# A change to a kernel

A Trainium2 kernel in Tile. Each change is traced through the code before it is run; then its result is given, and at the end why.

## The inputs

From the reference program:

~~~python
D_MODEL = 1024
BATCH = 1
SEQ = 256
DEPTH = 2
N_A_LAYERS = DEPTH // 2
N_B_LAYERS = DEPTH - N_A_LAYERS
D_FF = 4 * D_MODEL
NORM_EPS = 1e-6
CHUNK = 128
SGU_WIDTH = D_MODEL
SGU_GROUPS = 8
SGU_GROUP_DIM = SGU_WIDTH // SGU_GROUPS
N_HEADS = 16
N_KV_HEADS = 4
HEADS_PER_GROUP = N_HEADS // N_KV_HEADS
HEAD_DIM = D_MODEL // N_HEADS
CMP_BLOCK = 32
CMP_STRIDE = 16
CMP_HIDDEN = 4 * HEAD_DIM
SEL_BLOCK = 64
N_SELECT = 16
WINDOW = 512
Q_BLOCK = 16
N_BRANCH = 3
FORCE_SCORE = 1e4
kernel_name = 'yoco_gmlp_nsa_hybrid'
_drawn_inputs = setup_inputs
def setup_inputs(seed: int = 0) -> dict:
    key = jax.random.key(seed)
    ks = jax.random.split(key, 32)
    f32 = jnp.float32
    D = D_MODEL
    n = lambda k, shape, s: jax.random.normal(k, shape, f32) * s
    HD = N_HEADS * HEAD_DIM
    return {
        'x': n(ks[0], (BATCH, SEQ, D), 1.0),
        'c': n(ks[1], (BATCH, D), 1.0),
        'ada_w': n(ks[2], (DEPTH, D, 6 * D), D ** -0.5),
        'ada_b': n(ks[3], (DEPTH, 6 * D), 0.05),
        'norm_g': 1.0 + n(ks[4], (DEPTH, 4, D), 0.1),
        'a_w_in': n(ks[5], (N_A_LAYERS, D, 2 * SGU_WIDTH), D ** -0.5),
        'a_ln_g': 1.0 + n(ks[6], (N_A_LAYERS, SGU_WIDTH), 0.1),
        'a_ln_b': n(ks[7], (N_A_LAYERS, SGU_WIDTH), 0.05),
        'a_w_s': n(ks[8], (N_A_LAYERS, SGU_GROUPS, CHUNK, CHUNK), CHUNK ** -0.5),
        'a_b_s': 1.0 + n(ks[9], (N_A_LAYERS, SGU_GROUPS, CHUNK), 0.1),
        'a_w_out': n(ks[10], (N_A_LAYERS, SGU_WIDTH, D), SGU_WIDTH ** -0.5),
        'kv_ada_w': n(ks[11], (D, 2 * D), D ** -0.5),
        'kv_ada_b': n(ks[12], (2 * D,), 0.05),
        'kv_norm_g': 1.0 + n(ks[13], (D,), 0.1),
        'kv_w': n(ks[14], (D, 2 * N_BRANCH * N_KV_HEADS * HEAD_DIM), D ** -0.5),
        'cmp_pos': n(ks[15], (2, CMP_BLOCK, HEAD_DIM), 0.5),
        'cmp_w1': n(ks[16], (2, CMP_BLOCK * HEAD_DIM, CMP_HIDDEN), (CMP_BLOCK * HEAD_DIM) ** -0.5),
        'cmp_b1': n(ks[17], (2, CMP_HIDDEN), 0.05),
        'cmp_w2': n(ks[18], (2, CMP_HIDDEN, HEAD_DIM), CMP_HIDDEN ** -0.5),
        'cmp_b2': n(ks[19], (2, HEAD_DIM), 0.05),
        'b_w_in': n(ks[20], (N_B_LAYERS, D, HD + N_BRANCH * N_HEADS), D ** -0.5),
        'b_w_out': n(ks[21], (N_B_LAYERS, HD, D), HD ** -0.5),
        'ff_w_in': n(ks[22], (DEPTH, D, D_FF), D ** -0.5),
        'ff_w_out': n(ks[23], (DEPTH, D_FF, D), D_FF ** -0.5),
    }
def setup_inputs(seed=0):
    import zlib
    import numpy as np
    out = dict(_drawn_inputs(seed))
    spreads = {}
    factors = {'a_ln_b': 3.981, 'cmp_b1': 6.759, 'cmp_b2': 3.673}
    for name, (base, spread) in spreads.items():
        noise = np.random.default_rng([zlib.crc32(name.encode()), seed]).standard_normal(out[name].shape)
        drawn = base * np.exp(spread * noise) if base else spread * noise
        out[name] = __import__('jax').numpy.asarray(drawn.astype(out[name].dtype))
    for name, factor in factors.items():
        out[name] = (out[name] * factor).astype(out[name].dtype)
    return out
~~~

## The kernel

This version passes the check below. Parts that the changes do not touch are left out, as marked.

~~~python
from contextlib import ExitStack, contextmanager
import concourse.bass as bass
import concourse.tile as tile
from concourse import mybir
from concourse.masks import make_identity
from concourse._compat import with_exitstack
F32 = mybir.dt.float32
F32R = mybir.dt.float32r
AF = mybir.ActivationFunctionType
ALU = mybir.AluOpType
AX = mybir.AxisListType
PSUM = bass.MemoryType.PSUM
P = 128
D = 1024
KB = D // P
T = 256
FF = 4096
EPS = 1e-6
NEG = -1e30
RING = 7
LAG = (5, 7, 5, 7)
MORE = 5
ADA_PE = {"sh10", "sc10", "g10", "sh20", "g11", "sh21", "sc21"}
HOLD = (7, 2)
HF = 1
HNAMES = ('ff', 'kv')
RA = (8, 1)
LA = (6, 3)
SETUP = ((2, 1), (3, 0), (2, 2))
SHUN = ('kv_0', 'kv_512', 'kv_1024', 'ain')
CB = 1
ALT = {"bout_7"}
INA = ()
RAW = 6
SY = [(0, g, 2) for g in range(4)] + [(1, g, h) for g in range(3) for h in (1, 3)]
OC = 0
MP = ()
MS = 0
PRI = 1000
RATES = (1.5, 0.6, 0.9, 0.3)
@with_exitstack
def trunk(ctx: ExitStack, tc: tile.TileContext, x, c, ada_w, ada_b, norm_g, a_w_in, a_ln_g, a_ln_b,
          a_w_s, a_b_s, a_w_out, kv_ada_w, kv_ada_b, kv_norm_g, kv_w, cmp_pos, cmp_w1, cmp_b1,
          cmp_w2, cmp_b2, b_w_in, b_w_out, ff_w_in, ff_w_out, out):
    nc = tc.nc
    cp = ctx.enter_context(tc.tile_pool(name="cp", bufs=1))
    rawp = ctx.enter_context(tc.tile_pool(name="rawp", bufs=RAW))
    wp = ctx.enter_context(tc.tile_pool(name="wp", bufs=RING))
    hp = ctx.enter_context(tc.tile_pool(name="hp", bufs=2))
    accp = ctx.enter_context(tc.tile_pool(name="accp", bufs=1))
    tp = ctx.enter_context(tc.tile_pool(name="tp", bufs=4))
    rp = ctx.enter_context(tc.tile_pool(name="rp", bufs=3))
    gp = ctx.enter_context(tc.tile_pool(name="gp", bufs=2))
    sp = ctx.enter_context(tc.tile_pool(name="sp", bufs=14))
    psY = ctx.enter_context(tc.tile_pool(name="psY", bufs=4, space=PSUM))
    psA = ctx.enter_context(tc.tile_pool(name="psA", bufs=2, space=PSUM))
    psT = ctx.enter_context(tc.tile_pool(name="psT", bufs=2, space=PSUM))
    def tmp(name, dt=F32, shape=(P, D)):
        return tp.tile(list(shape), dt, tag="tmp", name=name)
    def pt_tile(name, dt=F32):
        return psT.tile([P, 512], dt, tag="t", name=name)
    def y_tile(name):
        return psY.tile([P, 512], F32, tag="y", name=name)
    def half(hf):
        return slice(hf * 512, hf * 512 + 512)
    def blocks(ap):
        return ap.rearrange("p (k q) -> p k q", q=P)
    xs = [cp.tile([P, D], F32, tag=f"x{ck}", name=f"x{ck}") for ck in range(2)]
    rows = tmp("rows", shape=(P, 2, P))
    crow = rp.tile([KB, P], F32, tag="r", name="crow")
    nc.scalar.dma_start(crow, c.rearrange("b (k p) -> (b k) p", p=P))
    ident = cp.tile([P, P], F32, tag="ident", name="ident")
    make_identity(nc, ident)
    identr = cp.tile([P, P], F32R, tag="identr", name="identr")
    nc.vector.tensor_copy(identr, ident)
    ones = cp.tile([P, P], F32, tag="ones", name="ones")
    nc.gpsimd.memset(ones, 1.0)
    mhalf = cp.tile([P, 1], F32, tag="mhalf", name="mhalf")
    nc.gpsimd.memset(mhalf, -0.5)
    sel = cp.tile([P, 2, P], F32, tag="sel", name="sel")
# ... lines 81 to 83 left out
    maskn = cp.tile([P, 2, P], F32R, tag="maskn", name="maskn")
# ... lines 85 to 89 left out
    cval = cp.tile([P, 2, 16], F32, tag="cval", name="cval")
    cneg = cp.tile([P, 2, 16], F32, tag="cneg", name="cneg")
    nc.gpsimd.memset(cval, 1.0)
    nc.gpsimd.memset(cneg, 0.0)
    for t_, fill in ((cval, 0.0), (cneg, NEG)):
        nc.gpsimd.affine_select(out=t_, in_=t_, compare_op=ALU.is_ge, fill=fill, base=-31,
                                pattern=[[P, 2], [-16, 16]], channel_multiplier=1)
    pt = pt_tile("pt_c")
    nc.tensor.transpose(pt[:, 0:KB], crow, ident[:KB, :KB])
    ccol = cp.tile([P, KB], F32, tag="ccol", name="ccol")
    nc.vector.tensor_copy(ccol, pt[:, 0:KB])
    cact = cp.tile([P, KB], F32, tag="cact", name="cact")
    first = nc.scalar.activation(cact, ccol, AF.Exp, scale=-1.0)
    nc.vector.tensor_scalar(cact, cact, 1.0, None, ALU.add)
    nc.vector.reciprocal(cact, cact)
    nc.vector.tensor_tensor(cact, cact, ccol, ALU.mult)
    cact32 = cp.tile([P, KB, 32], F32, tag="cact32", name="cact32")
    nc.vector.tensor_copy(cact32, cact[:, :, None].to_broadcast([P, KB, 32]))
    def behind(ins, prev):
        tc.add_manual_dep(ins.ins, prev.ins.name,
                          mybir.DependencyInfo(mybir.DependencyClass.NoSync, mybir.DependencyReason.DATA),
                          reason="critical chain first")
    def load_rows():
        behind(nc.scalar.dma_start(rows[0:64, 0, :], norm_g.rearrange("l j (k p) -> (l j k) p", p=P)), first)
        behind(nc.scalar.dma_start(rows[64:72, 0, :], kv_norm_g.rearrange("(k p) -> k p", p=P)), first)
        behind(nc.scalar.dma_start(rows[72:80, 0, :], a_b_s.rearrange("l g t -> (l g) t")), first)
        behind(nc.scalar.dma_start(rows[80:112, 0, :], cmp_pos.rearrange("j (o q) d -> (j o) (q d)", q=2)), first)
        behind(nc.scalar.dma_start(rows[0:96, 1, :], ada_b.rearrange("l (k p) -> (l k) p", p=P)), first)
        behind(nc.scalar.dma_start(rows[96:112, 1, :], kv_ada_b.rearrange("(k p) -> k p", p=P)), first)
    cols = cp.tile([P, 112], F32, tag="cols", name="cols")
    bcols = cp.tile([P, 112], F32, tag="bcols", name="bcols")
    def turn_rows():
        pt = pt_tile("pt_rows")
        nc.tensor.transpose(pt[:, 0:112], rows[:112, 0, :], ident[:112, :112])
        nc.tensor.transpose(pt[:, 128:240], rows[:112, 1, :], ident[:112, :112])
        nc.vector.tensor_copy(cols, pt[:, 0:112])
        nc.vector.tensor_copy(bcols, pt[:, 128:240])
    def ngcol(i):
        return cols[:, i * 8:(i + 1) * 8]
    bscol = cols[:, 72:80]
    poscol = cols[:, 80:112]
    modcol = {}
    modrow = {}
    modhalf = {}
    def ada_vec(key, w_ap, b_ap, bcol, kind, ng, on_pe):
        def raw_tile(kb):
            raw = rawp.tile([P, D], F32, tag="raw", name=f"aw_{key}_{kb}")
            nc.sync.dma_start(raw, w_ap[kb * P:(kb + 1) * P, :])
            return raw
        if on_pe:
            pv = y_tile(f"pv_{key}")
            if kind == "row":
                ngq = rp.tile([P, 512], F32, tag="r", name=f"ngq_{key}")
                nc.gpsimd.memset(ngq, 0.0)
                for q in range(2):
                    nc.sync.dma_start(ngq[64 * q:64 * q + 64:32, :], ng.rearrange("(h n) -> h n", h=2))
                br = tmp(f"br_{key}")
                nc.sync.dma_start(br[0:1, :], b_ap)
                for hf in range(2):
                    nc.tensor.matmul(pv[32 * hf:32 * hf + 32, :], ones[0:1, 0:32], br[0:1, half(hf)],
                                     start=True, stop=False)
            for kb in range(KB):
                raw = raw_tile(kb)
                for hf in range(2):
                    q = 32 * (2 * (kb % 2) + hf)
                    nc.tensor.matmul(pv[q:q + 32, :], cact32[:, kb, :], raw[:, half(hf)],
                                     start=(kb == 1 or (kb == 0 and kind != "row")), stop=(kb >= KB - 2))
                yield
            rb = rp.tile([P, 512], F32, tag="r", name=f"rb_{key}")
            if kind == "row":
                nc.vector.tensor_tensor(rb, pv, ngq, ALU.mult)
            else:
                nc.scalar.activation(rb, pv, AF.Copy)
        else:
            acc = accp.tile([P, D], F32, tag="acc", name=f"acc_{key}")
            if kind == "row":
                nc.gpsimd.memset(acc, 0.0)
                nc.sync.dma_start(acc[0:1, :], b_ap)
            for kb in range(KB):
                raw = raw_tile(kb)
                cs = cact[:, kb:kb + 1]
                if kb == 0 and kind != "row":
                    nc.vector.tensor_scalar(acc, raw, cs, None, ALU.mult)
                else:
                    nc.vector.scalar_tensor_tensor(acc, raw, cs, acc, ALU.mult, ALU.add)
                yield
        if kind == "row":
            def finish():
                if not on_pe:
                    ngb = tmp(f"ngb_{key}")
                    nc.sync.dma_start(ngb, ng.partition_broadcast(P))
                g = gp.tile([P, D], F32, tag="g", name=f"g_{key}")
                for hf in range(2):
                    pg = pt_tile(f"pg_{key}_{hf}")
                    if on_pe:
                        nc.tensor.matmul(pg, sel[:, hf, :], rb, start=True, stop=True)
                        nc.scalar.activation(g[:, half(hf)], pg, AF.Copy)
                    else:
                        nc.tensor.matmul(pg, ones, acc[:, half(hf)], start=True, stop=True)
                        nc.vector.tensor_tensor(g[:, half(hf)], pg, ngb[:, half(hf)], ALU.mult)
                return g
            modrow[key] = finish()
        else:
            col = cp.tile([P, KB], F32, tag=f"col_{key}", name=f"col_{key}")
            if on_pe:
                pc = pt_tile(f"pc_{key}")
                for j in range(4):
                    nc.tensor.transpose(pc[:, j * P:(j + 1) * P], rb[:, j * P:(j + 1) * P], ident)
                nc.vector.tensor_reduce(col.rearrange("p (h j) -> p h j", h=2),
                                        pc.rearrange("p (j a h r) -> p h j a r", j=4, a=2, h=2)[:, :, :, :, 0],
                                        AX.X, ALU.add)
            else:
                for hf in range(2):
                    pc = pt_tile(f"pc_{key}_{hf}")
                    for j in range(4):
                        kb = hf * 4 + j
                        nc.tensor.transpose(pc[:, j * P:(j + 1) * P], acc[:, kb * P:(kb + 1) * P], ident)
                    nc.vector.tensor_reduce(col[:, hf * 4:hf * 4 + 4], blocks(pc), AX.X, ALU.add)
            nc.vector.tensor_tensor(col, col, bcols[:, bcol:bcol + 8], ALU.add)
            if ng is not None:
                nc.vector.scalar_tensor_tensor(col, col, 1.0, ng, ALU.add, ALU.mult)
            modcol[key] = col
        yield
    def ada_half(key, w_ap, bcol, ng, hf):
        pv = y_tile(f"pv_{key}_{hf}")
        for s in range(4):
            raw = rawp.tile([P, 2, 512], F32, tag="raw", name=f"aw_{key}_{hf}_{s}")
            nc.sync.dma_start(raw, w_ap[s * 2 * P:(s + 1) * 2 * P, half(hf)].rearrange("(k p) n -> p k n", p=P))
            for j in range(2):
                kb = 2 * s + j
                q = 32 * (kb % 4)
                nc.tensor.matmul(pv[q:q + 32, :], cact32[:, kb, :], raw[:, j, :], start=(kb < 4), stop=(kb >= 4))
            yield
        rb = rp.tile([P, 512], F32, tag="r", name=f"rb_{key}_{hf}")
        nc.scalar.activation(rb, pv, AF.Copy)
        if key not in modhalf:
            modhalf[key] = (cp.tile([P, KB], F32, tag=f"col_{key}", name=f"col_{key}"), set())
        col = modhalf[key][0][:, hf * 4:hf * 4 + 4]
        pc = pt_tile(f"pc_{key}_{hf}")
        for j in range(4):
            nc.tensor.transpose(pc[:, j * P:(j + 1) * P], rb[:, j * P:(j + 1) * P], ident)
        nc.vector.tensor_reduce(col, pc.rearrange("p (j a r) -> p j a r", j=4, a=4)[:, :, :, 0], AX.X, ALU.add)
        nc.vector.tensor_tensor(col, col, bcols[:, bcol + hf * 4:bcol + hf * 4 + 4], ALU.add)
        if ng is not None:
            nc.vector.scalar_tensor_tensor(col, col, 1.0, ng[:, hf * 4:hf * 4 + 4], ALU.add, ALU.mult)
        modhalf[key][1].add(hf)
        modcol[key] = modhalf[key][0]
        yield
    def ada_layer(l, idx, name, kind, ng, on_pe):
        return ada_vec(f"{name}{l}", ada_w[l, :, idx * D:(idx + 1) * D], ada_b[l:l + 1, idx * D:(idx + 1) * D],
                       l * 48 + idx * 8, kind, ng, on_pe)
    bg = [
        ada_half("sh10", ada_w[0, :, 0:D], 0, None, 0),
        ada_half("sc10", ada_w[0, :, D:2 * D], 8, ngcol(0), 0),
        ada_half("sh10", ada_w[0, :, 0:D], 0, None, 1),
        ada_half("sc10", ada_w[0, :, D:2 * D], 8, ngcol(0), 1),
        ada_layer(0, 2, "g1", "row", norm_g[0, 1, :], "g10" in ADA_PE),
        ada_layer(0, 3, "sh2", "col", None, "sh20" in ADA_PE),
        ada_layer(0, 4, "sc2", "col", ngcol(2), "sc20" in ADA_PE),
        ada_layer(0, 5, "g2", "row", norm_g[0, 3, :], "g20" in ADA_PE),
        ada_vec("kvsh", kv_ada_w[:, 0:D], None, 96, "col", None, "kvsh" in ADA_PE),
        ada_vec("kvsc", kv_ada_w[:, D:2 * D], None, 104, "col", ngcol(8), "kvsc" in ADA_PE),
        ada_layer(1, 0, "sh1", "col", None, "sh11" in ADA_PE),
        ada_layer(1, 1, "sc1", "col", ngcol(4), "sc11" in ADA_PE),
        ada_layer(1, 2, "g1", "row", norm_g[1, 1, :], "g11" in ADA_PE),
        ada_layer(1, 3, "sh2", "col", None, "sh21" in ADA_PE),
        ada_layer(1, 4, "sc2", "col", ngcol(6), "sc21" in ADA_PE),
        ada_layer(1, 5, "g2", "row", norm_g[1, 3, :], "g21" in ADA_PE),
    ]
    starts = [0] * 7 + [1] * 5 + [2] * 3 + [3]
    phase = [0]
    def bg_step():
        while bg and starts[-len(bg)] <= phase[0]:
            try:
                next(bg[0])
                return
            except StopIteration:
                bg.pop(0)
    def need(*keys):
        while any(k not in modcol and k not in modrow for k in keys):
            bg_step()
    def need_half(hf, *keys):
        while any(k not in modhalf or hf not in modhalf[k][1] for k in keys):
            bg_step()
    def gate_row(key):
        need(key)
        return modrow[key]
    wcache = {}
    spare = []
    wmore = []
    held = []
    wcount = [0]
    def open_more(i):
        cm = tc.tile_pool(name=f"wp{i}", bufs=MORE)
        wmore.extend([cm.__enter__(), cm])
    def close_more():
        wmore[1].__exit__(None, None, None)
        wmore.clear()
    def weight(key, dst_src):
        if key in wcache:
            return wcache.pop(key)
        raw = rawp.tile([P, D], F32, tag="raw", name=f"w_{key}")
        n = dst_src(raw)
        pool = wp
        if wmore and key.rsplit("_", 1)[0] not in SHUN:
            wcount[0] += 1
            if wcount[0] * MORE % (RING + MORE) < MORE:
                pool = wmore[0]
        if key in ALT:
            hi = accp.tile([P, D], F32R, tag="acc", name=f"wh_{key}")
            lo = rawp.tile([P, D], F32R, tag="raw", name=f"wl_{key}")
        elif spare and key in INA:
            hi = spare[0].tile([P, D], F32R, tag="hi", name=f"wh_{key}", bufs=2)
            lo = spare[0].tile([P, D], F32R, tag="lo", name=f"wl_{key}", bufs=2)
        else:
            hi = pool.tile([P, D], F32R, tag="hi", name=f"wh_{key}")
            lo = pool.tile([P, D], F32R, tag="lo", name=f"wl_{key}")
        i1 = nc.scalar.activation(hi[:, :n], raw[:, :n], AF.Copy)
        i2 = nc.vector.tensor_tensor(lo[:, :n], raw[:, :n], hi[:, :n].bitcast(F32), ALU.subtract)
        if held:
            held[0] -= 1
# ... lines 311 to 316 left out
        return hi, lo
    def w512(key, w_ap, s, n0):
        def load(raw):
            nc.sync.dma_start(raw.rearrange("p (k n) -> p k n", k=2),
                              w_ap[s * 2 * P:(s + 1) * 2 * P, n0:n0 + 512].rearrange("(k p) n -> p k n", p=P))
            return D
        return weight(key, load)
    def w1024(key, w_ap, kb):
        def load(raw):
            nc.sync.dma_start(raw, w_ap[kb * P:(kb + 1) * P, :])
            return D
        return weight(key, load)
    def mm3(ps, hh, hl, wh, wl, start, stop):
        nc.tensor.matmul(ps, hh, wh, start=start, stop=False)
        nc.tensor.matmul(ps, hh, wl, start=False, stop=False)
        nc.tensor.matmul(ps, hl, wh, start=False, stop=stop)
    def split_out(hi, lo, src):
        return (nc.scalar.activation(hi, src, AF.Copy),
                nc.vector.tensor_tensor(lo, src, hi.bitcast(F32), ALU.subtract))
    @contextmanager
    def urgent(on):
        if on and PRI:
            with tc.high_priority(offset=PRI):
                yield
        else:
            yield
    def small(name, n=1):
        return sp.tile([P, 16], F32, tag="small", name=name)[:, :n]
    def rms_rstd(srcs, name):
        v = small(f"ms_{name}", 2)
        for hf in range(2):
            junk = rp.tile([P, 512], F32, tag="r", name=f"junk_{name}_{hf}")
            nc.scalar.activation(junk, srcs[hf], AF.Square, scale=1.0 / 32.0, accum_out=v[:, hf:hf + 1])
        rs = small(f"rs_{name}")
        nc.gpsimd.tensor_scalar(rs, v[:, 0:1], v[:, 1:2], EPS, ALU.add, ALU.add)
        nc.gpsimd.tensor_tensor(rs, rs, mhalf, ALU.pow)
        return rs
    def hpair(name):
        return (hp.tile([P, KB, P], F32R, tag="hh", name=f"hh_{name}"),
                hp.tile([P, KB, P], F32R, tag="hl", name=f"hl_{name}"))
    def modulated(name, parts, sh, sc):
        with urgent(name[-1] == "1"):
            need(sh, sc)
            hh, hl = hpair(name)
            h = tmp(f"h_{name}")
            for hf in range(2):
                for j in range(4):
                    kb = hf * 4 + j
                    nc.vector.tensor_scalar(h[:, kb * P:(kb + 1) * P], parts[hf][:, j * P:(j + 1) * P],
                                            modcol[sc][:, kb:kb + 1], modcol[sh][:, kb:kb + 1], ALU.mult, ALU.add)
                last = split_out(hh[:, hf * 4:hf * 4 + 4, :], hl[:, hf * 4:hf * 4 + 4, :], blocks(h[:, half(hf)]))
                if name[-1] == "0" and hf == HF and name[:2] in HNAMES:
                    held[:] = [HOLD[0], last[0], last[1]]
            return hh, hl
    def normed(ck, name):
        with urgent(name[-1] == "1"):
# ... lines 373 to 376 left out
            for hf in range(2):
                nc.vector.tensor_scalar(xh[:, half(hf)], x_[:, half(hf)], rs, None, ALU.mult)
                pt = pt_tile(f"ptx_{name}_{hf}")
                for j in range(4):
                    kb = hf * 4 + j
# ... lines 382 to 384 left out
    def residual(ck, y, gkey, name):
        with urgent(name[-1] == "1"):
            g = gate_row(gkey)
            t = tmp(f"res_{name}")
            for hf in range(2):
                nc.vector.tensor_tensor(t[:, half(hf)], y[hf], g[:, half(hf)], ALU.mult)
            rs = rms_rstd(y, f"y{name}")
            for hf in range(2):
                q = half(hf)
                nc.vector.scalar_tensor_tensor(xs[ck][:, q], t[:, q], rs, xs[ck][:, q], ALU.mult, ALU.add)
    def proj512(ck, name, w_ap, n0, pair):
        hh, hl = pair
        pa = psA.tile([P, 512], F32, tag="a", name=f"pa_{name}_{n0}_{ck}")
        for s in range(4):
            wh, wl = w512(f"{name}_{n0}_{s}", w_ap, s, n0)
            for j in range(2):
                kb = 2 * s + j
                q = slice(j * 512, j * 512 + 512)
                mm3(pa, hh[:, kb, :], hl[:, kb, :], wh[:, q], wl[:, q], kb == 0, kb == KB - 1)
            yield pa
    def acc1024(y, hh, hl, wh, wl, start, stop):
        for hf in range(2):
            q = slice(hf * 512, hf * 512 + 512)
            mm3(y[hf], hh, hl, wh[:, q], wl[:, q], start, stop)
    def transpose_split(src, hh, hl, name):
        pt = pt_tile(f"pts_{name}")
        for j in range(4):
            nc.tensor.transpose(pt[:, j * P:(j + 1) * P], src[:, j * P:(j + 1) * P], ident)
        split_out(hh, hl, pt.rearrange("p (k q) -> p k q", q=P))
    def feed_forward(ck, l):
        nm = f"ff{l}_{ck}"
        pair = modulated(nm, normed(ck, nm), f"sh2{l}", f"sc2{l}")
        y = [y_tile(f"y_{nm}_{hf}") for hf in range(2)]
        parts = {}
        def stage_in(fb):
            pa = None
            for pa in proj512(ck, f"fi{l}", ff_w_in[l], fb * 512, pair):
                yield
            r = rp.tile([P, 512], F32, tag="r", name=f"r_{nm}_{fb}")
            nc.scalar.activation(r, pa, AF.Relu)
            nc.scalar.activation(r, r, AF.Square)
            hh = rp.tile([P, 4, P], F32R, tag="rh", name=f"rh_{nm}_{fb}", bufs=4)
            hl = rp.tile([P, 4, P], F32R, tag="rl", name=f"rl_{nm}_{fb}", bufs=4)
            transpose_split(r, hh, hl, f"{nm}_{fb}")
            parts[fb] = (hh, hl)
        yield from stage_in(0)
        for fb in range(8):
# ... lines 432 to 434 left out
            for j in range(4):
# ... lines 436 to 438 left out
                yield
        residual(ck, y, f"g2{l}", nm)
    sgu = {}
    def sgu_setup(pool):
        lng = pool.tile([P, D], F32, tag="lng", name="lng", bufs=1)
        lnb = pool.tile([P, D], F32, tag="lnb", name="lnb", bufs=1)
        for dst, src in ((lng, a_ln_g), (lnb, a_ln_b)):
            nc.sync.dma_start(dst, src[0, :].partition_broadcast(P))
            yield
        ws = tmp("ws", shape=(P, 8, P))
        nc.sync.dma_start(ws, a_w_s[0].rearrange("g t s -> t g s"))
        nc.gpsimd.affine_select(out=ws, in_=ws, compare_op=ALU.is_ge, fill=0.0, base=0,
                                pattern=[[0, 8], [-1, P]], channel_multiplier=1)
        wsT = pool.tile([P, 8, P], F32, tag="wsT", name="wsT", bufs=1)
        for hf in range(2):
            pt = pt_tile(f"ptws_{hf}")
            for j in range(4):
                nc.tensor.transpose(pt[:, j * P:(j + 1) * P], ws[:, hf * 4 + j, :], ident)
            nc.vector.tensor_copy(wsT[:, hf * 4:hf * 4 + 4, :], pt.rearrange("p (k q) -> p k q", q=P))
        sgu.update(lng=lng, lnb=lnb, wsT=wsT)
        yield
    xhs = {}
    def first_xh(ck):
        if ck not in xhs:
            x_ = xs[ck]
            nc.sync.dma_start(x_, x[0, ck * P:(ck + 1) * P, :])
            rs = rms_rstd([x_[:, half(0)], x_[:, half(1)]], f"xmix0_{ck}")
            xhs[ck] = tmp(f"xh_mix0_{ck}")
            for hf in range(2):
                nc.vector.tensor_scalar(xhs[ck][:, half(hf)], x_[:, half(hf)], rs, None, ALU.mult)
        return xhs[ck]
    def gmlp(ck, pool):
        nm = f"mix0_{ck}"
        xh = first_xh(ck)
        hh, hl = pair = hpair(nm)
        v = pool.tile([P, D], F32, tag="v", name=f"v_{ck}")
        u = pool.tile([P, D], F32, tag="u", name=f"u_{ck}")
        pas = {}
        for b in (2, 3):
            pas[b] = psA.tile([P, 512], F32, tag="a", name=f"pa_ain_{b}_{ck}") if ck == 0 else y_tile(f"pa_ain_{b}_{ck}")
        for hf in range(2):
            need_half(hf, "sh10", "sc10")
            pt = pt_tile(f"ptx_{nm}_{hf}")
            for j in range(4):
                kb = hf * 4 + j
                nc.tensor.transpose(pt[:, j * P:(j + 1) * P], xh[:, kb * P:(kb + 1) * P], ident)
            h = rp.tile([P, 512], F32, tag="r", name=f"h_{nm}_{hf}")
            for j in range(4):
                kb = hf * 4 + j
                nc.vector.tensor_scalar(h[:, j * P:(j + 1) * P], pt[:, j * P:(j + 1) * P],
                                        modcol["sc10"][:, kb:kb + 1], modcol["sh10"][:, kb:kb + 1], ALU.mult, ALU.add)
            split_out(hh[:, hf * 4:hf * 4 + 4, :], hl[:, hf * 4:hf * 4 + 4, :], blocks(h))
            for b in (2, 3):
                for s in (2 * hf, 2 * hf + 1):
                    wh, wl = w512(f"ain_{b}_{s}", a_w_in[0], s, b * 512)
                    if ck == 0 and (b, s) in SETUP:
                        next(setup, None)
                    for j in range(2):
                        kb = 2 * s + j
                        mm3(pas[b], hh[:, kb, :], hl[:, kb, :], wh[:, half(j)], wl[:, half(j)], kb == 0, kb == KB - 1)
                    yield
                if hf == 1:
                    nc.scalar.activation(v[:, half(b - 2)], pas[b], AF.Gelu_apprx_tanh)
        mix = None
        for b in (3, 0, 1):
            pa = None
            if b < 2:
                for pa in proj512(ck, "ain", a_w_in[0], b * 512, pair):
                    yield
                nc.scalar.activation(u[:, half(b)], pa, AF.Gelu_apprx_tanh)
            if b == 3:
                st = small(f"st_{ck}", 12)
# ... lines 511 to 514 left out
                rs = small(f"rs_ln_{ck}")
                nc.gpsimd.tensor_scalar(rs, mv[:, 1:2], EPS, None, ALU.add)
                nc.gpsimd.tensor_tensor(rs, rs, mhalf, ALU.pow)
                nc.vector.tensor_scalar(v, v, mv[:, 0:1], rs, ALU.subtract, ALU.mult)
                nc.vector.tensor_tensor(v, v, sgu["lng"], ALU.mult)
                nc.vector.tensor_tensor(v, v, sgu["lnb"], ALU.add)
                mix = [y_tile(f"mix_{ck}_{hf}") for hf in range(2)]
                for g in range(8):
                    nc.tensor.matmul(mix[g // 4][:, (g % 4) * P:(g % 4 + 1) * P], sgu["wsT"][:, g, :],
                                     v[:, g * P:(g + 1) * P], start=True, stop=True)
        for g in range(8):
            q = slice(g * P, (g + 1) * P)
            nc.vector.scalar_tensor_tensor(u[:, q], mix[g // 4][:, (g % 4) * P:(g % 4 + 1) * P], bscol[:, g:g + 1], u[:, q], ALU.add, ALU.mult)
        hh, hl = hpair(f"ao_{ck}")
        for hf in range(2):
# ... lines 530 to 532 left out
    def gmlp_out(ck):
        hh, hl = sgu[f"h{ck}"]
        y = [y_tile(f"y_mix0_{ck}_{hf}") for hf in range(2)]
        for kb in range(KB):
            wh, wl = w1024(f"aout_{kb}", a_w_out[0], kb)
            acc1024(y, hh[:, kb, :], hl[:, kb, :], wh, wl, kb == 0, kb == KB - 1)
            yield
        residual(ck, y, "g10", f"mix0_{ck}")
    at = {}
    state = {}
    ends = [False, False]
    def nsa_setup(pool):
        at["kT"] = pool.tile([P, 4, 2, 2, T], F32R, tag="kT", name="kT", bufs=1)
        at["V"] = pool.tile([P, 2, 2, 256], F32, tag="V", name="V", bufs=1)
        at["kT2"] = pool.tile([P, 2, 4, P], F32, tag="kT2", name="kT2", bufs=1)
        at["kc"] = pool.tile([P, 4, 2, 16], F32R, tag="kc2", name="kc2", bufs=1)
        at["gate"] = [pool.tile([P, 16, 3], F32, tag=f"gate{i}", name=f"gate{i}", bufs=1) for i in range(2)]
    def keys_values(ck, pair):
        tok = slice(ck * P, (ck + 1) * P)
        for blk in (0, 1, 2):
# ... lines 553 to 555 left out
            if blk == 0:
                if ck == 0:
                    yield lambda: ends[1]
                    close_more()
                    state["cm"] = tc.tile_pool(name="nsa", bufs=1)
# ... lines 561 to 564 left out
            if blk:
# ... lines 566 to 568 left out
                for dup in range(2):
                    nc.scalar.activation(ke[:, 0, :, dup, :], kp, AF.Copy)
                for dup in range(2):
                    nc.vector.tensor_tensor(ke[:, 1, :, dup, :], kp, ke[:, 0, :, dup, :].bitcast(F32), ALU.subtract)
                nc.scalar.activation(V[:, ck, br, :], pa[:, 256:512], AF.Copy)
                for hl in range(2):
                    pt = pt_tile(f"ptk_{ck}_{br}_{hl}", F32R)
                    for g in range(4):
                        nc.tensor.transpose(pt[:, g * P:(g + 1) * P],
                                            ke[:, hl, g, :, :].rearrange("p a d -> p (a d)"), identr)
                    nc.scalar.activation(kT[:, :, hl, br, tok], blocks(pt), AF.Copy)
            else:
                kd = tmp(f"kd_{ck}", F32, (P, 8, 2, 64))
                kp = pa.rearrange("p (g d) -> p g d", d=64)
                nc.scalar.activation(kd[:, :, 0, :], kp, AF.Copy)
                nc.vector.tensor_copy(kd[:, :, 1, :], kp)
                for j in range(2):
                    pt = pt_tile(f"ptc_{ck}_{j}")
                    for g in range(4):
                        nc.tensor.transpose(pt[:, g * P:(g + 1) * P],
                                            kd[:, j * 4 + g, :, :].rearrange("p a d -> p (a d)"), ident)
                    pv = pt.rearrange("p (g q two) -> p g q two", g=4, two=2)
                    nc.scalar.activation(kT2[0:64, j, :, ck * 64:ck * 64 + 64], pv[0:64, :, :, 0], AF.Copy)
                    nc.vector.tensor_copy(kT2[64:128, j, :, ck * 64:ck * 64 + 64], pv[64:128, :, :, 1])
            if ck == 1 and blk == CB:
                compress(pool)
    def compress(pool):
        kT2 = at["kT2"]
        w2r = pool.tile([P, 2, 2, 64], F32, tag="w2r", name="w2r", bufs=1)
        nc.scalar.dma_start(w2r, cmp_w2.rearrange("j (k p) d -> p j k d", p=P))
        w2k = pool.tile([P, 2, 2, 64], F32, tag="w2k", name="w2k", bufs=1)
        for dup in range(2):
            nc.gpsimd.tensor_copy(w2k[:, :, dup, :], w2r[:, 0, :, :])
        b1 = rp.tile([1, 2, 256], F32, tag="r", name="b1")
        nc.scalar.dma_start(b1, cmp_b1[None, :, :])
        b2c = pool.tile([P, 1], F32, tag="b2c", name="b2c", bufs=1)
        for dup in range(2):
            nc.scalar.dma_start(b2c[dup * 64:dup * 64 + 64, :], cmp_b2[0, :].rearrange("(d o) -> d o", o=1))
        b2r = pool.tile([P, 64], F32, tag="b2r", name="b2r", bufs=1)
        nc.scalar.dma_start(b2r, cmp_b2[1, :].partition_broadcast(P))
        ph = y_tile("ph")
        for oh in range(2):
            blk = []
            for j in range(2):
                bt = rp.tile([P, 8, 4, 15], F32, tag="rl", name=f"blk_{j}_{oh}", bufs=4)
# ... lines 614 to 618 left out
            for q in range(2):
                raws = []
                for j in range(2):
                    raw = rawp.tile([P, 4, 256], F32, tag="raw", name=f"w1_{j}_{oh}_{q}")
# ... lines 623 to 632 left out
        hid = rp.tile([P, 256], F32, tag="r", name="hid")
        for j in range(2):
            nc.scalar.activation(hid[64 * j:64 * j + 60, :], ph[64 * j:64 * j + 60, 0:256], AF.Gelu_apprx_tanh)
        hk = pool.tile([P, 2, 4, 16], F32, tag="hk", name="hk", bufs=1)
        hv = [rp.tile([P, 4, 4, 32], F32, tag="rl", name=f"hv_{k}", bufs=4) for k in range(2)]
# ... lines 638 to 655 left out
        kc = pool.tile([P, 4, 16], F32, tag="kc", name="kc", bufs=1)
        nc.vector.tensor_scalar(kc, pk[:, 0:64].rearrange("p (g c) -> p g c", g=4), b2c, None, ALU.add)
        split_out(at["kc"][:, :, 0, :], at["kc"][:, :, 1, :], kc)
        pv = pt_tile("pv")
# ... lines 660 to 663 left out
        at["vc"] = pool.tile([P, 4, 4, 64], F32, tag="kT2", name="vc", bufs=1)
# ... lines 665 to 670 left out
    def queries(ck, pair, b, pool):
# ... lines 672 to 678 left out
        for gg in range(2):
            qT = pool.tile([P, 4, P], F32R, tag="qT", name=f"qT_{ck}_{b}_{gg}", bufs=4)
# ... lines 681 to 686 left out
    def gates(ck, pair):
        hh, hl = pair
        if "gate" not in wcache:
            raw = rawp.tile([P, D], F32, tag="raw", name="w_gate")
            rv = raw[:, 0:384].rearrange("p (k n) -> p k n", k=KB)
            nc.sync.dma_start(rv, b_w_in[0, :, 1024:1072].rearrange("(k p) n -> p k n", p=P))
            wg = wp.tile([P, KB, 2, 48], F32R, tag="hi", name="wg")
# ... lines 694 to 696 left out
        pa = psA.tile([P, 2, 48], F32, tag="a", name=f"pg_{ck}")
        for kb in range(KB):
# ... lines 699 to 701 left out
        gl = rp.tile([P, 48], F32, tag="r", name=f"gl_{ck}")
# ... lines 703 to 709 left out
    def scores(ck, g, pool):
# ... lines 711 to 714 left out
        pr = [pool.tile([P, 2, nk], F32, tag=f"p{ck}", name=f"p_{ck}_{g}_{h}", bufs=5 - 2 * ck)
              if ck == 0 or h >= 2 else rp.tile([P, 2, nk], F32, tag="rl", name=f"p_{ck}_{g}_{h}", bufs=4)
              for h in range(4)]
        den = small(f"den_{ck}_{g}", 8)
        for h0 in range(0, 4, per):
            sc = (psY.tile([P, per, 2, nk], F32, tag="y", name=f"sc_{ck}_{g}_{h0}") if (ck, g, h0) in SY else
                  psA.tile([P, per, 2, nk], F32, tag="a", name=f"sc_{ck}_{g}_{h0}"))
# ... lines 722 to 736 left out
    def weighted(ck, g, pr, den, oT):
        V = at["V"]
# ... lines 739 to 744 left out
        for br in range(2):
# ... lines 746 to 748 left out
            for kc in range(ck + 1):
# ... lines 750 to 752 left out
                pT = rp.tile([P, 512], F32, tag="rh", name=f"pT_{ck}_{g}_{br}_{kc}", bufs=4)
# ... lines 754 to 758 left out
    def attend_cmp(ck, p2, oT):
        gate = at["gate"][ck][:, 8 * p2:8 * p2 + 8, 0]
        cs = psA.tile([P, 8, 2, 16], F32, tag="a", name=f"cs_{ck}_{p2}")
# ... lines 762 to 766 left out
        nm = f"{ck}_{p2}"
        shp = [P, 8, 16]
        sm = rp.tile(shp, F32, tag="r", name=f"sm_{nm}")
# ... lines 770 to 781 left out
        pc = rp.tile([P, 8, 32], F32, tag="r", name=f"pc_{nm}")
        nc.gpsimd.memset(pc, 0.0)
        nc.vector.tensor_tensor(pc[:, :, 0:16], sm, den[:, :, None].to_broadcast(shp), ALU.mult)
        pt = pt_tile(f"ptcm_{nm}")
# ... lines 786 to 788 left out
        pcT = rp.tile([P, 2, P], F32, tag="rh", name=f"pcT_{nm}", bufs=4)
# ... lines 790 to 794 left out
    def nsa(ck, parts):
        nm = f"mix1_{ck}"
        xT = tmp(f"xT_{nm}")
        for hf in range(2):
# ... lines 799 to 804 left out
        hh = hl = None
        for p2 in range(2):
# ... lines 807 to 814 left out
            if p2 == 0 and OC:
                o0 = tmp(f"o0_{ck}", F32, (P, 512))
                nc.scalar.activation(o0, oT, AF.Copy)
            elif p2 == 0:
                o0 = oT
            else:
                hh, hl = hpair(f"o_{ck}")
                for i, o in enumerate((o0, oT)):
                    split_out(hh[:, 4 * i:4 * i + 4, :], hl[:, 4 * i:4 * i + 4, :], blocks(o))
            yield
        at[f"o{ck}"] = (hh, hl)
    def nsa_out(ck):
        hh, hl = at[f"o{ck}"]
        y = [y_tile(f"y_mix1_{ck}_{hf}") for hf in range(2)]
        for p2 in range(2):
            for h in range(4):
                kb = p2 * 4 + h
                def load(raw):
                    for gp2 in range(2):
                        r0 = ((2 * p2 + gp2) * 4 + h) * 64
                        nc.sync.dma_start(raw[gp2 * 64:gp2 * 64 + 64, :], b_w_out[0, r0:r0 + 64, :])
                    return D
                wh, wl = weight(f"bout_{kb}", load)
                acc1024(y, hh[:, kb, :], hl[:, kb, :], wh, wl, kb == 0, kb == KB - 1)
                yield
        residual(ck, y, "g11", f"mix1_{ck}")
    marks = [None] * 4
    phase1 = [0]
    def next_phase(ck):
        if ck == 0:
            marks[phase[0]] = tc.cur_priority
            phase[0] += 1
        else:
            phase1[0] += 1
    def drive(stages):
        gens = [stages(0), stages(1)]
        done = [False, False]
        pos = [0, 0]
        credit = 0.0
        hold = None
        while not all(done):
            if hold and hold():
                hold = None
            if not done[0] and (done[1] or (pos[0] - pos[1] <= (LAG[phase[0]] if phase[0] or pos[0] > LA[0] else LA[1]) and not hold)):
                ck = 0
            else:
                ck = 1
            mark = marks[phase1[0]] if ck == 1 and phase1[0] in MP else None
            lead = 0 if mark is None else max(0, tc.cur_priority - mark - MS)
            try:
                if lead:
                    with tc.high_priority(offset=lead):
                        r = next(gens[ck])
                else:
                    r = next(gens[ck])
                if callable(r):
                    assert ck == 0
                    hold = r
                    continue
                pos[ck] += 1
            except StopIteration:
                done[ck] = True
            if ck == 0:
                credit += RATES[phase[0]] if phase[0] or pos[0] > RA[0] else RA[1]
                while credit >= 1.0:
                    credit -= 1.0
                    bg_step()
    def chunk(ck):
# ... lines 883 to 900 left out
        yield from nsa_out(ck)
        next_phase(ck)
        yield from feed_forward(ck, 1)
        for hf in range(2):
            nc.sync.dma_start(out[0, ck * P:(ck + 1) * P, half(hf)], xs[ck][:, half(hf)])
        yield
    sgu_cm = tc.tile_pool(name="sgu", bufs=2)
    sgu_pool = sgu_cm.__enter__()
    spare.append(sgu_pool)
    for _ in range(4):
        bg_step()
    load_rows()
    setup = sgu_setup(sgu_pool)
    turn_rows()
    first_xh(0)
    need_half(0, "sh10", "sc10")
    drive(chunk)
    if wmore:
        close_more()
_INS = ['x', 'c', 'ada_w', 'ada_b', 'norm_g', 'a_w_in', 'a_ln_g', 'a_ln_b', 'a_w_s', 'a_b_s', 'a_w_out',
        'kv_ada_w', 'kv_ada_b', 'kv_norm_g', 'kv_w', 'cmp_pos', 'cmp_w1', 'cmp_b1', 'cmp_w2', 'cmp_b2',
        'b_w_in', 'b_w_out', 'ff_w_in', 'ff_w_out']
_OUTS = [((1, 256, 1024), 'float32')]
def kernel(**inputs):
    import numpy as _np
# ... lines 926 to 931 left out
    for name in _INS:
        a = _np.ascontiguousarray(inputs[name])
        arrays[f"in_{name}_dram"] = a
        args.append(nc.dram_tensor(f"in_{name}_dram", a.shape, _mybir.dt.from_np(a.dtype), kind="ExternalInput").ap())
    for i, (shape, dtype) in enumerate(_OUTS):
        dt = _mybir.dt.from_np(_np.dtype(dtype))
        args.append(nc.dram_tensor(f"out_{i}_dram", shape, dt, kind="ExternalOutput").ap())
# ... lines 939 to 943 left out
~~~

## The check

Each version is built for the chip and then run in the instruction-level simulator with its race detector on. The run must end, and the outputs must be finite and agree with the reference within bounds. A version can fail by a data race, a semaphore race, a deadlock, NaN or inf, wrong values, a read of memory that it has not written, or a refusal by the build. The simulator fills memory that was never written with NaN and refuses most reads of bytes that still belong to an earlier tile. Tile gives a tile its slot at its first write; tiles of one tag take their slots in the order in which the code first writes them, while other ready work may be reordered; a deadlock over slots is found when the kernel is built.

## Change 1, to the kernel above

~~~diff
--- before.py
+++ after.py
@@ -31,13 +31,14 @@
 CB = 1
 ALT = {"bout_7"}
 INA = ()
+NP = 4
 RAW = 6
 SY = [(0, g, 2) for g in range(4)] + [(1, g, h) for g in range(3) for h in (1, 3)]
 OC = 0
 MP = ()
 MS = 0
 PRI = 1000
-RATES = (1.5, 0.6, 0.9, 0.3)
+RATES = (1.75, 0.6, 0.9, 0.3)
 @with_exitstack
 def trunk(ctx: ExitStack, tc: tile.TileContext, x, c, ada_w, ada_b, norm_g, a_w_in, a_ln_g, a_ln_b,
           a_w_s, a_b_s, a_w_out, kv_ada_w, kv_ada_b, kv_norm_g, kv_w, cmp_pos, cmp_w1, cmp_b1,
@@ -130,7 +131,7 @@
     poscol = cols[:, 80:112]
     modcol = {}
     modrow = {}
-    modhalf = {}
+    modpart = {}
     def ada_vec(key, w_ap, b_ap, bcol, kind, ng, on_pe):
         def raw_tile(kb):
             raw = rawp.tile([P, D], F32, tag="raw", name=f"aw_{key}_{kb}")
@@ -210,39 +211,41 @@
                 nc.vector.scalar_tensor_tensor(col, col, 1.0, ng, ALU.add, ALU.mult)
             modcol[key] = col
         yield
-    def ada_half(key, w_ap, bcol, ng, hf):
-        pv = y_tile(f"pv_{key}_{hf}")
-        for s in range(4):
-            raw = rawp.tile([P, 2, 512], F32, tag="raw", name=f"aw_{key}_{hf}_{s}")
-            nc.sync.dma_start(raw, w_ap[s * 2 * P:(s + 1) * 2 * P, half(hf)].rearrange("(k p) n -> p k n", p=P))
-            for j in range(2):
-                kb = 2 * s + j
+    def ada_part(key, w_ap, bcol, ng, part):
+        W = D // NP
+        n = D // W
+        c0, nb = part * KB // NP, KB // NP
+        pv = y_tile(f"pv_{key}_{part}")
+        for s in range(KB // n):
+            raw = rawp.tile([P, n, W], F32, tag="raw", name=f"aw_{key}_{part}_{s}")
+            nc.sync.dma_start(raw, w_ap[s * n * P:(s + 1) * n * P, part * W:(part + 1) * W]
+                              .rearrange("(k p) n -> p k n", p=P))
+            for j in range(n):
+                kb = n * s + j
                 q = 32 * (kb % 4)
-                nc.tensor.matmul(pv[q:q + 32, :], cact32[:, kb, :], raw[:, j, :], start=(kb < 4), stop=(kb >= 4))
+                nc.tensor.matmul(pv[q:q + 32, 0:W], cact32[:, kb, :], raw[:, j, :], start=(kb < 4), stop=(kb >= 4))
             yield
-        rb = rp.tile([P, 512], F32, tag="r", name=f"rb_{key}_{hf}")
-        nc.scalar.activation(rb, pv, AF.Copy)
-        if key not in modhalf:
-            modhalf[key] = (cp.tile([P, KB], F32, tag=f"col_{key}", name=f"col_{key}"), set())
-        col = modhalf[key][0][:, hf * 4:hf * 4 + 4]
-        pc = pt_tile(f"pc_{key}_{hf}")
-        for j in range(4):
+        rb = rp.tile([P, W], F32, tag="r", name=f"rb_{key}_{part}")
+        nc.scalar.activation(rb, pv[:, 0:W], AF.Copy)
+        if key not in modpart:
+            modpart[key] = (cp.tile([P, KB], F32, tag=f"col_{key}", name=f"col_{key}"), set())
+        col = modpart[key][0][:, c0:c0 + nb]
+        pc = pt_tile(f"pc_{key}_{part}")
+        for j in range(nb):
             nc.tensor.transpose(pc[:, j * P:(j + 1) * P], rb[:, j * P:(j + 1) * P], ident)
-        nc.vector.tensor_reduce(col, pc.rearrange("p (j a r) -> p j a r", j=4, a=4)[:, :, :, 0], AX.X, ALU.add)
-        nc.vector.tensor_tensor(col, col, bcols[:, bcol + hf * 4:bcol + hf * 4 + 4], ALU.add)
+        nc.vector.tensor_reduce(col, pc[:, 0:W].rearrange("p (j a r) -> p j a r", j=nb, a=4)[:, :, :, 0], AX.X, ALU.add)
+        nc.vector.tensor_tensor(col, col, bcols[:, bcol + c0:bcol + c0 + nb], ALU.add)
         if ng is not None:
-            nc.vector.scalar_tensor_tensor(col, col, 1.0, ng[:, hf * 4:hf * 4 + 4], ALU.add, ALU.mult)
-        modhalf[key][1].add(hf)
-        modcol[key] = modhalf[key][0]
+            nc.vector.scalar_tensor_tensor(col, col, 1.0, ng[:, c0:c0 + nb], ALU.add, ALU.mult)
+        modpart[key][1].add(part)
+        modcol[key] = modpart[key][0]
         yield
     def ada_layer(l, idx, name, kind, ng, on_pe):
         return ada_vec(f"{name}{l}", ada_w[l, :, idx * D:(idx + 1) * D], ada_b[l:l + 1, idx * D:(idx + 1) * D],
                        l * 48 + idx * 8, kind, ng, on_pe)
     bg = [
-        ada_half("sh10", ada_w[0, :, 0:D], 0, None, 0),
-        ada_half("sc10", ada_w[0, :, D:2 * D], 8, ngcol(0), 0),
-        ada_half("sh10", ada_w[0, :, 0:D], 0, None, 1),
-        ada_half("sc10", ada_w[0, :, D:2 * D], 8, ngcol(0), 1),
+        *[ada_part(f"{n}10", ada_w[0, :, i * D:(i + 1) * D], 8 * i, g, part)
+          for part in range(NP) for i, (n, g) in enumerate((("sh", None), ("sc", ngcol(0))))],
         ada_layer(0, 2, "g1", "row", norm_g[0, 1, :], "g10" in ADA_PE),
         ada_layer(0, 3, "sh2", "col", None, "sh20" in ADA_PE),
         ada_layer(0, 4, "sc2", "col", ngcol(2), "sc20" in ADA_PE),
@@ -256,7 +259,7 @@
         ada_layer(1, 4, "sc2", "col", ngcol(6), "sc21" in ADA_PE),
         ada_layer(1, 5, "g2", "row", norm_g[1, 3, :], "g21" in ADA_PE),
     ]
-    starts = [0] * 7 + [1] * 5 + [2] * 3 + [3]
+    starts = [0] * (2 * NP + 3) + [1] * 5 + [2] * 3 + [3]
     phase = [0]
     def bg_step():
         while bg and starts[-len(bg)] <= phase[0]:
@@ -268,8 +271,8 @@
     def need(*keys):
         while any(k not in modcol and k not in modrow for k in keys):
             bg_step()
-    def need_half(hf, *keys):
-        while any(k not in modhalf or hf not in modhalf[k][1] for k in keys):
+    def need_part(part, *keys):
+        while any(k not in modpart or part not in modpart[k][1] for k in keys):
             bg_step()
     def gate_row(key):
         need(key)
@@ -476,20 +479,21 @@
         pas = {}
         for b in (2, 3):
             pas[b] = psA.tile([P, 512], F32, tag="a", name=f"pa_ain_{b}_{ck}") if ck == 0 else y_tile(f"pa_ain_{b}_{ck}")
-        for hf in range(2):
-            need_half(hf, "sh10", "sc10")
-            pt = pt_tile(f"ptx_{nm}_{hf}")
-            for j in range(4):
-                kb = hf * 4 + j
+        for part in range(NP):
+            need_part(part, "sh10", "sc10")
+            c0, nb = part * KB // NP, KB // NP
+            pt = pt_tile(f"ptx_{nm}_{part}")
+            for j in range(nb):
+                kb = c0 + j
                 nc.tensor.transpose(pt[:, j * P:(j + 1) * P], xh[:, kb * P:(kb + 1) * P], ident)
-            h = rp.tile([P, 512], F32, tag="r", name=f"h_{nm}_{hf}")
-            for j in range(4):
-                kb = hf * 4 + j
+            h = rp.tile([P, nb * P], F32, tag="r", name=f"h_{nm}_{part}")
+            for j in range(nb):
+                kb = c0 + j
                 nc.vector.tensor_scalar(h[:, j * P:(j + 1) * P], pt[:, j * P:(j + 1) * P],
                                         modcol["sc10"][:, kb:kb + 1], modcol["sh10"][:, kb:kb + 1], ALU.mult, ALU.add)
-            split_out(hh[:, hf * 4:hf * 4 + 4, :], hl[:, hf * 4:hf * 4 + 4, :], blocks(h))
+            split_out(hh[:, c0:c0 + nb, :], hl[:, c0:c0 + nb, :], blocks(h))
             for b in (2, 3):
-                for s in (2 * hf, 2 * hf + 1):
+                for s in range(part * 4 // NP, (part + 1) * 4 // NP):
                     wh, wl = w512(f"ain_{b}_{s}", a_w_in[0], s, b * 512)
                     if ck == 0 and (b, s) in SETUP:
                         next(setup, None)
@@ -497,7 +501,7 @@
                         kb = 2 * s + j
                         mm3(pas[b], hh[:, kb, :], hl[:, kb, :], wh[:, half(j)], wl[:, half(j)], kb == 0, kb == KB - 1)
                     yield
-                if hf == 1:
+                if part == NP - 1:
                     nc.scalar.activation(v[:, half(b - 2)], pas[b], AF.Gelu_apprx_tanh)
         mix = None
         for b in (3, 0, 1):
@@ -907,13 +911,13 @@
     sgu_cm = tc.tile_pool(name="sgu", bufs=2)
     sgu_pool = sgu_cm.__enter__()
     spare.append(sgu_pool)
-    for _ in range(4):
+    for _ in range(4 * 2 // NP):
         bg_step()
     load_rows()
     setup = sgu_setup(sgu_pool)
     turn_rows()
     first_xh(0)
-    need_half(0, "sh10", "sc10")
+    need_part(0, "sh10", "sc10")
     drive(chunk)
     if wmore:
         close_more()
~~~

### Trace

1. The hunks in order.
   - `NP = 4` is added; `RATES[0]` goes from 1.5 to 1.75.
   - `modhalf` becomes `modpart`, and `ada_half` becomes `ada_part`, touching tags `raw`, `y`, `r`, `t` and `col_sh10`/`col_sc10`.
   - The four half entries of `bg` become eight parts, and `starts` gets `2 * NP + 3` zeros.
   - `need_half` becomes `need_part`.
   - The loop of `gmlp` runs over four parts: `ptx`, `h`, slices of `hh`/`hl`, and the order of the `ain` weights.
   - The start-up loop makes `4 * 2 // NP` steps, and the first need is for part 0.

2. Shapes in `ada_part`. W = 256, n = 4, nb = 2, c0 = 0, 2, 4, 6. `range(KB // n)` gives s = 0, 1. `raw` is [128, 4, 256], 4 KiB per partition as before. The source rows are 512s..512s+511 and the columns 256·part..+255; `"(k p) n -> p k n"` gives k = 4, which matches. Over the eight parts 16 raw tiles are drawn, the same as four halves of four.

3. Do the PSUM groups stay right? s = 0 gives kb 0..3 at q = 0, 32, 64, 96 with `start=(kb < 4)`; s = 1 gives kb 4..7 at the same quadrants, adding, with stop. The Trainium skill's PSUM page says a start clears bits over the bank on the quadrants written, so the four starts do not clear each other. Only columns 0..255 are written, and `pv[:, 0:W]` reads exactly those on all 128 partitions.

4. The turn to columns. `rb` is [128, 256]; transposes j = 0, 1 fill `pc[:, 0:256]`. `pc[:, 0:W]` with j = 2, a = 4 leaves r = 32, and taking index 0 gives [128, 2, 4]; the reduce gives [128, 2], the shape of `col[:, c0:c0 + nb]`. Each quadrant's 32 rows are equal, so one from each of four sums all eight kb. The bias slice `bcol + c0` with bcol 0 or 8 and `ng[:, c0:c0 + nb]` name the same D blocks. VectorE takes one PSUM input there. This closes.

5. Is `bcols` written before it is read? Two start-up `bg_step()` calls run s = 0 and s = 1 of sh10 part 0 and stop at the second `yield`. The tail with `bcols` runs in step three, from `need_part(0, ...)`, after `turn_rows()`. Four start-up steps would have run it too early; `range(4 * 2 // NP)` closes this.

6. Queue bookkeeping. `bg` holds 8 + 12 = 20 entries; `starts` is 11 + 5 + 3 + 1 = 20. The zeros cover the eight parts, g10, sh20 and sc20, as before. The comprehension yields sh, sc for each part, keys `sh10`, `sc10`.

7. `gmlp`. Part p transposes kb 2p, 2p+1, scales into `h` [128, 256], and splits into `hh[:, c0:c0 + nb, :]`; `blocks(h)` gives k = 2. `range(part * 4 // NP, (part + 1) * 4 // NP)` is the single s = p, whose matmuls read kb 2p and 2p+1: just the blocks written. Start falls at part 0, stop at part 3, and the Gelu at `part == NP - 1`, the last trip. Each `pas[b]` has its own bank, so b = 2 and 3 interleave freely.

8. Weights and setup. The order becomes (2,0),(3,0),(2,1),(3,1),(2,2),(3,2),(2,3),(3,3) for both chunks, one weight per yield, eight yields as before. The lead stays at most 6 against a ring of 7. The setup steps now fire at (3,0), (2,1), (2,2): lng, lnb, then wsT with `sgu.update`. All three precede the `b == 3` block reading `sgu`. The lines of `weight` that store into the cache are left out.

9. Could slots of tag `y` (4) close a cycle? Counted by hand, taking `gmlp` as the chunk's first stage (those lines are left out): part 0 takes bg steps 1–6, ck0's first two yields 7, 8; part 1 is forced to 12. After ck0's fourth yield ck1 starts and writes `pas[2]`. ck0's fifth forces step 18, its seventh forces 24 and begins `pv_g10` at 25. Order: sh10_2, pas2, sc10_2, sh10_3, pas3, sc10_3, g10, then ck0's two `mix`. The part tiles leave on their own copy. At ck0's ninth trip pas2, pas3, g10 and two mix tiles make five, so the last mix waits.

10. Who frees a slot there? `pas` of ck1 needs weights that ck0 loaded by its eighth trip and columns done by step 24, all earlier in tags `raw`, `t` and `r`. `pv_g10` already has a slot, so its raws drain. Neither needs the waiting `mix`. sh20 starts at about ck0's trip 13, when ck1 is at 7; it waits on pas2, again independent. ck1's second mix waits for ck0's mix, whose weights need ring slots freed by ck1's `proj512`, which does not read mix. No cycle appears.

11. Tags `tmp` (4) and `r` (3). Live in `tmp`: xh0, xh1, ws, br_g10; rows are gone after `turn_rows`. In `r`, ngq is held until `rb_g10`, leaving two slots for short-lived `h`, junk and `rb`; `h` and `rb` are each read at once after their write, and junk is never read. `t` tiles likewise depend only on columns traced before.

12. The rate of 1.75. By ck0's trip 16 bg is at step 40, where 1.5 with 20 half steps stood at 36; the offset is the four extra part steps, so progress is level. Later it runs slightly ahead, and `starts[-len(bg)] <= phase[0]` halts at g20 until phase 1.

13. Forecast: no fault found in shapes, order or slots. The riskiest new access is the early read of `bcols`, closed by the two start-up steps; the slot order of `y` closes by the count in steps 9 and 10. What remains is the unseen part of `chunk`. A pass is expected.

Verdict before the run: it passes the check (chance of passing: 93 in 100).

### Result

The version passed the check.

## Why change 1 passed

A near version deadlocked:

~~~text
DeadlockException: Deadlock detected!
Tile acc_g20_1162 (needed by I-1163, InstMemset from kernel.py::167) is waiting for a slot of tag 'acc' of pool 'accp' (bufs=1); all of that tag's slots are held by acc_sc20_937.
Tile pc_sc20_0_1106 (needed by I-1107, InstMatmult from kernel.py::207) is waiting for a slot of tag 't' of pool 'psT' (bufs=2); all of that tag's slots are held by ptx_ff0_0_0_1094, ptx_ff0_0_1_1100.
Tile aw_g20_2_1250 (needed by I-1251, InstDMACopy from kernel.py::138) is waiting for a slot of tag 'raw' of pool 'rawp' (bufs=6); all of that tag's slots are held by aw_g20_0_1165, aw_g20_1_1198, w_fi0_0_2_1168, w_fi0_0_3_1186, w_fi0_512_0_1220, w_fi0_512_1_1238.
[cut]
~~~

From that version to this one:

~~~diff
--- before.py
+++ after.py
@@ -26,5 +26,5 @@
 HNAMES = ('ff', 'kv')
 RA = (8, 1)
-LA = (8, 1)
+LA = (6, 3)
 SETUP = ((2, 1), (3, 0), (2, 2))
 SHUN = ('kv_0', 'kv_512', 'kv_1024', 'ain')
@@ -39,5 +39,5 @@
 MS = 0
 PRI = 1000
-RATES = (1.5, 0.6, 0.9, 0.3)
+RATES = (1.75, 0.6, 0.9, 0.3)
 @with_exitstack
 def trunk(ctx: ExitStack, tc: tile.TileContext, x, c, ada_w, ada_b, norm_g, a_w_in, a_ln_g, a_ln_b,
~~~

The tightest place is `sc20`. In `pair = modulated(nm, normed(ck, nm), ...)` Python runs `normed` first, so two `ptx` tiles take both slots of tag `t` before `need(sh, sc)`. If `sc20` is unfinished then, its `pc` tile needs a slot that only the `tensor_scalar` reading `modcol[sc]` frees.

The eight parts cost 24 background steps against 20 for the halves, so `sc20` ends at step 51 instead of 47. After ck0's trip 8 the count is 26. If `gmlp` has 16 yields and `gmlp_out` eight, with no extra yield in the left-out lines, `feed_forward` begins after trip 24. At 1.5 that gives 26 + 24 = 50, one short. At `RATES = (1.75, ...)` step 51 is reached by trip 23. The old halves had 24 + 24 = 48 of 47. `LA` differs between the two versions as well, but `credit` grows only on ck0's trips and ck1 trails ck0 under either setting, so `LA` does not enter this count.

The near run shows that missing step: `pc_sc20_0` waits while `ptx_ff0_0_0` and `ptx_ff0_0_1` hold tag `t`. `acc_sc20` therefore keeps the single `acc` slot from `acc_g20`; the `raw` waits likely follow. The rule comes from the code's slot counts and the message: no tile may wait for a slot whose holder waits for that tile's result.

On a chip. No chip run of this version is shown, and a pass in the simulator leaves that open.

The trace in hindsight. The forecast was right. Steps 9 and 10 decided it, with a `y` order that recounts correctly. The real margin was only brushed in step 12: it has 40 against 36 at trip 16 and the stop at g20, but it never carries the count to trip 24 or asks whether step 51 comes before `normed` takes tag `t`. Step 13 names `bcols` as the riskiest access, while the near run failed over tag `t`. Step 8 leaves the store in `weight` open; step 9 assumes that `gmlp` comes first in `chunk`. The pass settles that the built order has no slot cycle.

To carry over. When a change adds steps to a paced background queue, recount whether each result is finished before the consumer takes the slots its last step needs; here 50 steps against 51 decided it.
